# A change to a kernel

A Trainium2 kernel in Tile. Each change is traced through the code before it is run; then its result is given, and at the end why.

## The inputs

From the reference program:

~~~python
D_MODEL = 1024
BATCH = 1
SEQ = 512
DEPTH = 1
RET_HEADS = D_MODEL // 256
RET_QK_DIM = D_MODEL
RET_V_DIM = 2 * D_MODEL
RET_HEAD_QK = RET_QK_DIM // RET_HEADS
RET_HEAD_V = RET_V_DIM // RET_HEADS
RET_CHUNK = 128
ROPE_BASE = 10000.0
GN_EPS = 1e-5
CONV_DIM = D_MODEL
CONV_WIDTH = 31
LN_EPS = 1e-5
RMS_EPS = 1e-6
IN_SPLITS = (RET_QK_DIM, RET_QK_DIM, RET_V_DIM, RET_V_DIM, CONV_DIM, CONV_DIM, CONV_DIM, D_MODEL, D_MODEL)
IN_WIDTH = sum(IN_SPLITS)
MEM_LEN = 256
EPS = 1e-6
HEAD_DIM = 64
ATTN_WIDTH = D_MODEL // 2
ATTN_Q_HEADS = ATTN_WIDTH // HEAD_DIM
ATTN_KV_HEADS = 2
ATTN_REP = ATTN_Q_HEADS // ATTN_KV_HEADS
KV_WIDTH = ATTN_KV_HEADS * HEAD_DIM
WINDOW = 128
ATTN_BLOCK = 128
SGU_WIDTH = D_MODEL - ATTN_WIDTH
SGU_GROUP_DIM = 64
SGU_GROUPS = SGU_WIDTH // SGU_GROUP_DIM
SGU_CHUNK = 128
IN_WIDTH_2 = ATTN_WIDTH + 2 * KV_WIDTH + 2 * SGU_WIDTH
X_HEADS = 4
X_HEAD_DIM = D_MODEL // X_HEADS
N_GROUPS = 4
EXPERTS_PER_GROUP = 8
TOP_K = 2
MOE_BLOCK = 256
def setup_inputs(seed=0):
    out = dict(first_inputs(seed))
    for name, value in second_inputs(seed + 1).items():
        if name != "x":
            out[name + "_2"] = value
    return out
def setup_inputs(seed=0):
    import zlib
    import numpy as np
    out = dict(_drawn_inputs(seed))
    spreads = {}
    factors = {'conv_b': 4.25,
     'conv_ln_g': 4.19,
     'conv_ln_b': 8.0,
     'post_norm_g': 3.744,
     'q_norm_2': 2.953,
     'attn_sinks_2': 4.419,
     'sgu_norm_2': 4.14,
     'out_norm_sgu_2': 2.86,
     'norm_cross_2': 6.414,
     'norm_mem_2': 5.247,
     'cq_norm_2': 5.503,
     'ck_norm_2': 5.935,
     'norm_ffn_2': 8.0}
    for name, (base, spread) in spreads.items():
        noise = np.random.default_rng([zlib.crc32(name.encode()), seed]).standard_normal(out[name].shape)
        drawn = base * np.exp(spread * noise) if base else spread * noise
        out[name] = __import__('jax').numpy.asarray(drawn.astype(out[name].dtype))
    for name, factor in factors.items():
        out[name] = (out[name] * factor).astype(out[name].dtype)
    return out
~~~

## The kernel

This version passes the check below. Parts that the changes do not touch are left out, as marked.

~~~python
import math
from collections import deque
from contextlib import ExitStack
import numpy as np
import concourse.bass as bass
import concourse.tile as tile
from concourse import mybir
F32 = mybir.dt.float32
F32R = mybir.dt.float32r
I32 = mybir.dt.int32
BF16 = mybir.dt.bfloat16
U32 = mybir.dt.uint32
AF = mybir.ActivationFunctionType
OP = mybir.AluOpType
AX = mybir.AxisListType
PSUM = bass.MemoryType.PSUM
DRAM = bass.MemoryType.DRAM
T, D = 512, 1024
KT = D // 128
NT = T // 128
TWO_PI = 2.0 * math.pi
PI_C1 = 6.28125
PI_C2 = round((TWO_PI - PI_C1) * 2.0 ** 19) / 2.0 ** 19
PI_C3 = TWO_PI - PI_C1 - PI_C2
PI_F = 3.1415925
C_TRI, C_SGU, C_BAND, C_IOTA, C_FREQ, C_M0, C_M1, C_RR, C_E32, C_PIX, C_G32, C_PAD = (
    0, 128, 256, 512, 576, 577, 578, 580, 644, 676, 678, 710)
C_N = 750
CAP = 64
# ... lines 30 to 53 left out
V_SPEC = [("pre_norm_g", 8), ("conv_b", 8), ("conv_ln_g", 8), ("conv_ln_b", 8), ("norm_mem_2", 8),
          ("b_ada", 24), ("ck_norm_2", 2), ("c", 8), ("post_norm_g", 8), ("norm_ffn_2", 8)]
V_OFF = {}
# ... lines 57 to 60 left out
V_N = _o
R_SPEC = ["q_norm_2", "k_norm_2", "attn_sinks_2", "sgu_norm_2", "cq_norm_2"]
# ... lines 63 to 78 left out
class Ring:
    def __init__(self):
        self.slots, self.i = [], 0
    def add(self, *tiles):
        self.slots.append(tiles)
    def next(self):
        self.i += 1
        t = [p.tile(shape, dtype, name=name) for p, name, shape, dtype in self.slots[(self.i - 1) % len(self.slots)]]
        return t if len(t) > 1 else t[0]
def build(tc, I, out):
    nc = tc.nc
    V, A, G, PE = nc.vector, nc.scalar, nc.gpsimd, nc.tensor
    es = ExitStack()
    def pool(name, **kw):
        return tc.tile_pool(name=name, bufs=kw.pop("bufs", 1), reuse_waits="tile", **kw)
# ... lines 94 to 96 left out
    dp = es.enter_context(tc.tile_pool(name="scratch", bufs=1, space=DRAM))
    sp = es.enter_context(pool("small", bufs=4))
    wp = es.enter_context(pool("wring"))
    def ps():
        return pp.tile([128, 512], F32, name="ps")
    psx = [ps]
    raws, wsp = Ring(), Ring()
    RAW, HALF = [128, 4, 512], [128, 1024]
    for j in range(3):
        raws.add((wp, f"raw{j}", RAW, F32))
    def wsp_add(*pn):
        wsp.add(*[(p, n, HALF, F32R) for p, n in pn])
    for j in range(4):
        wsp_add((wp, f"wh{j}"), (wp, f"wl{j}"))
    def mm(o, l, r, start, stop):
        PE.matmul(o, l, r, start=start, stop=stop)
    def mm3(o, ah, al, bh, bl, start, stop):
        mm(o, al, bh, start, False)
        mm(o, ah, bl, False, False)
        mm(o, ah, bh, False, stop)
    def split(hi, lo, src, E=V):
        A.copy(hi, src)
        E.tensor_sub(lo, src, hi.bitcast(F32))
    bgq = deque()
    def bg(n):
        for _ in range(n):
            if bgq:
                bgq.popleft()()
    def wload(parts, k0, nk=4):
        r = raws.next()
        c = 0
        for ap in parts:
            n = ap.shape[1]
            nc.sync.dma_start(r[:, :nk, c:c + n],
                              ap[k0 * 128:(k0 + nk) * 128, :].rearrange("(k p) n -> p k n", p=128))
            c += n
        return r, c
    def wsplit(src, n=512, E=V):
        w = [t.rearrange("p (k n) -> p k n", k=2)[:, :, :n] for t in wsp.next()]
        split(w[0], w[1], src, E)
        return w
    lo_engine = [V]
    def chunks(parts, kt):
        for k0 in range(0, kt, 4):
            r, n = wload(parts, k0)
            for s in range(2):
                yield k0 + 2 * s, *wsplit(r[:, 2 * s:2 * s + 2, :n], n, lo_engine[0]), n
# ... lines 144 to 156 left out
    def proj_a(parts, xh, xl, kt, nbg=0, tiles=NT):
        b = [ps() for _ in range(tiles)]
        for k0, wh, wl, n in chunks(parts, kt):
            for m in range(tiles):
                c = slice(m * 128, m * 128 + 128)
                for j in range(2):
                    k = k0 + j
                    mm3(b[m][:, :n], xh[:, k, c], xl[:, k, c], wh[:, j, :n], wl[:, j, :n], k == 0, k == kt - 1)
            bg(nbg)
        return b
    cst = cp.tile([128, C_N], F32, name="cst")
    ident = cp.tile([128, 128], F32, name="ident")
    nc.scalar.dma_start(ident, I["ident"])
    mhalf = cp.tile([128, 32], F32, name="mhalf")
    V.memset(mhalf, -0.5)
    onesf = cp.tile([128, 128], F32, name="onesf")
    V.memset(onesf, 1.0)
    def rstd(o, ss, n, eps):
        V.tensor_scalar(o, ss, 1.0 / n, eps, OP.mult, OP.add)
        w = o.shape[1]
        G.tensor_tensor(o, o, mhalf[:, :w], op=OP.pow)
    def transpose(o, i):
        PE.transpose(o, i, ident[:i.shape[0], :i.shape[0]])
    p1 = ExitStack()
    hp = p1.enter_context(pool("h"))
    hH = hp.tile([128, KT, T], F32R, name="hH")
    hL = hp.tile([128, KT, T], F32R, name="hL")
    cosT = hp.tile([128, T], F32, name="cosT")
    sinT = hp.tile([128, T], F32, name="sinT")
    kscr = dp.tile([128, 2048], F32, name="kscr")
    vscr = dp.tile([128, 2048], F32, name="vscr")
    xscr = dp.tile([T, D], F32, name="xscr")
    slots = [dp.tile([CAP * 32, 2], F32, name=f"slots{m}") for m in range(NT)]
    p0 = ExitStack()
    zp = p0.enter_context(pool("p0", side="right"))
    memt = zp.tile([128, 2, D], F32, name="memt")
    for m in range(2):
        nc.sync.dma_start(memt[:, m, :], I["mem_2"][0, m * 128:(m + 1) * 128, :])
    vec = cp.tile([128, V_N], F32, name="vec")
    nc.scalar.dma_start(vec, I["vec"])
    def vcol(n, j):
        o = V_OFF[n] + j
        return vec[:, o:o + 1]
    junk = zp.tile([128, D], F32, name="junk")
    mH = zp.tile([128, KT, 256], F32R, name="mH")
    mL = zp.tile([128, KT, 256], F32R, name="mL")
    def mem_transposes(k2):
        b = ps()
        for j in range(2):
            for m in range(2):
                transpose(b[:, j * 256 + m * 128:j * 256 + m * 128 + 128],
                          memt[:, m, (2 * k2 + j) * 128:(2 * k2 + j + 1) * 128])
        return b
    def mem_features(k2, b):
        for j in range(2):
            k = 2 * k2 + j
            s = slice(j * 256, j * 256 + 256)
            A.activation(mH[:, k, :], b[:, s], AF.Copy, scale=vcol("norm_mem_2", k))
            V.scalar_tensor_tensor(mL[:, k, :], b[:, s], vcol("norm_mem_2", k), mH[:, k, :].bitcast(F32),
                                   op0=OP.mult, op1=OP.subtract)
    ssm = sp.tile([128, 2], F32, name="ssm")
    rsm = sp.tile([128, 2], F32, name="rsm")
    rsm2 = sp.tile([128, 2], F32, name="rsm2")
    def mem_scales():
        for m in range(2):
            A.activation(junk, memt[:, m, :], AF.Square, accum_out=ssm[:, m:m + 1])
        rstd(rsm, ssm, D, 1e-6)
        V.tensor_mul(rsm2, rsm, rsm)
    xt = zp.tile([128, NT, D], F32, name="xt")
    def x_load(m):
        nc.sync.dma_start(xt[:, m, :], I["x"][0, m * 128:(m + 1) * 128, :])
    ssx = sp.tile([128, 4], F32, name="ssx")
    rsx = sp.tile([128, 4], F32, name="rsx")
    adar = {}
    def ada_load(j, q):
        r = zp.tile([128, 4, 512], F32, name="adar", bufs=3)
        for i in range(2):
            c = i * D + j * 256
            nc.sync.dma_start(r[:, :, i * 256:i * 256 + 256],
                              I["w_ada"][0, q * 512:q * 512 + 512, c:c + 256].rearrange("(k p) n -> p k n", p=128))
        adar[j, q] = r
    ada_loads = deque((j, q) for j in range(4) for q in range(2))
    def ada_next(n):
        for _ in range(n):
            if ada_loads:
                ada_load(*ada_loads.popleft())
    def features(j):
        macc = zp.tile([128, 512], F32, name="macc", bufs=2)
# ... lines 245 to 257 left out
        modc = sp.tile([128, 4], F32, name="modc")
# ... lines 259 to 261 left out
        msc = sp.tile([128, 2], F32, name="msc")
        V.scalar_tensor_tensor(msc, modc[:, 2:], 1.0, vec[:, pg:pg + 2], op0=OP.add, op1=OP.mult)
        for i in range(2):
# ... lines 265 to 268 left out
            h32 = zp.tile([128, T], F32, name="h32", bufs=2)
# ... lines 270 to 279 left out
        def load(k0):
            if nraw[0] == 0:
                r = raws.next()
                for s in (0, 2):
                    nc.sync.dma_start(r[:, s:s + 2], w[s * 128:s * 128 + 256, :].rearrange("(k p) n -> p k n", p=128))
            else:
                r, n = wload([w], k0)
            nraw[0] += 1
            if nraw[0] > 1 and early:
                early.popleft()()
            return r
# ... lines 291 to 303 left out
    def key_norm(bk):
        ss = sp.tile([128, 4], F32, name="ssk")
# ... lines 306 to 309 left out
        rs = sp.tile([128, 4], F32, name="rsk")
# ... lines 311 to 315 left out
        for m in range(2):
            kn = zp.tile([128, 2, 256], F32, name="kn", bufs=2)
# ... lines 318 to 321 left out
    def key_store(nb, kns):
        kS = zp.tile([128, 2, 2, 256], F32, name="kS")
        for m in range(2):
            b = ps()
            for h in range(2):
                for dt in range(2):
                    transpose(b[:, (dt * 2 + h) * 128:(dt * 2 + h) * 128 + 128], kns[m][:, h, dt * 128:dt * 128 + 128])
            for dt in range(2):
                A.activation(kS[:, :, dt, m * 128:m * 128 + 128],
                             b[:, dt * 256:dt * 256 + 256].rearrange("p (h t) -> p h t", h=2),
                             AF.Copy, scale=vcol("ck_norm_2", dt))
        G.dma_start(kscr[:, nb * 1024:nb * 1024 + 1024], kS.rearrange("p a b c -> p (a b c)"))
    def value_store(nb, bv):
        for m in range(2):
            vS = zp.tile([128, 512], F32, name="vS", bufs=2)
            A.activation(vS, bv[m], AF.Copy, scale=rsm[:, m:m + 1])
            G.dma_start(vscr[:, m * D + nb * 512:m * D + nb * 512 + 512], vS)
    ck, cv_ = I["w_ck_2"], I["w_cv_2"]
    EN = mybir.EngineType
# ... lines 341 to 358 left out
    W = I["w_in"][0]
# ... lines 360 to 363 left out
    pos = zp.tile([128, T], I32, name="pos")
    nc.sync.dma_start(pos, I["positions"].to_broadcast([128, T]))
    ang = zp.tile([128, T], F32, name="ang")
    V.tensor_copy(ang, pos)
    V.tensor_scalar(ang, ang, cst[:, C_FREQ:C_FREQ + 1], None, OP.mult)
    nn = zp.tile([128, T], F32, name="nn")
# ... lines 370 to 378 left out
    cw = hp.tile([128, KT, 31], F32, name="cw")
# ... lines 380 to 383 left out
    ya = yp.tile([128, KT, T], F32, name="ya")
    p3 = ExitStack()
    rp = p3.enter_context(pool("ret", side="right"))
    ascr = dp.tile([128, KT, T], F32, name="ascr")
    csum = yp.tile([128, T], F32, name="csum")
    def conv_half(hf):
        bu = proj_b([W[:, 7168 + hf * 512:7168 + hf * 512 + 512]], hH, hL, KT) if hf else conv_gate
        sg = rp.tile([128, NT, 512], F32, name="zs")
# ... lines 392 to 394 left out
        for m in range(4):
            k = hf * 4 + m
            ap = rp.tile([128, 30 + T], F32, name=f"apad{m}")
# ... lines 398 to 400 left out
            def tap(j, k=k, ap=ap, st=st):
                if j == 0:
                    st["o"] = rp.tile([128, T], F32, name="cvo", bufs=2)
                    V.tensor_scalar(st["o"], ap[:, 0:T], cw[:, k, 0:1], vcol("conv_b", k), OP.mult, OP.add)
                else:
                    V.scalar_tensor_tensor(st["o"], ap[:, j:j + T], cw[:, k, j:j + 1], st["o"], op0=OP.mult, op1=OP.add)
                if j == 30:
                    if k == 0:
                        V.tensor_copy(csum, st["o"])
                    else:
                        V.tensor_add(csum, csum, st["o"])
                    G.dma_start(ascr[:, k, :], st["o"])
            for j in range(31):
                bgq.append(lambda j=j, tap=tap: tap(j))
    def transposes(h, y):
        yH = rp.tile([128, 4, T], F32R, name="yH")
        yL = rp.tile([128, 4, T], F32R, name="yL")
        for it in range(NT):
            b = ps()
            for f in range(4):
                transpose(b[:, f * 128:f * 128 + 128], y[it][:, f * 128:f * 128 + 128])
            s = slice(it * 128, it * 128 + 128)
            bb = b.rearrange("p (f t) -> p f t", f=4)
            A.copy(yH[:, :, s], bb)
            V.tensor_sub(yL[:, :, s], bb, yH[:, :, s].bitcast(F32))
        return yH, yL
    def ret_out(h, yH, yL, nbg):
        for nb in range(2):
            b = proj_b([I["w_ret_out"][0, h * 512:(h + 1) * 512, nb * 512:nb * 512 + 512]], yH, yL, 4, nbg)
            for m in range(4):
                k = nb * 4 + m
                if h == 0:
                    A.copy(ya[:, k, :], b[m])
                else:
                    V.tensor_add(ya[:, k, :], b[m], ya[:, k, :])
    NBG = 4
    conv_half(0)
    prev = None
    for h in range(4):
        dec = rp.tile([128, T], F32, name="dec", bufs=1)
# ... lines 441 to 445 left out
        for a in range(2):
            rH = rp.tile([128, 2, T], F32R, name=f"rH{a}")
            rL = rp.tile([128, 2, T], F32R, name=f"rL{a}")
            for s in range(2):
                t1 = rp.tile([128, T], F32, name="t1", bufs=2)
                t2 = rp.tile([128, T], F32, name="t2", bufs=2)
# ... lines 452 to 465 left out
        vH = rp.tile([128, NT, 512], F32R, name="vH")
        vL = rp.tile([128, NT, 512], F32R, name="vL")
        for m in range(NT):
            split(vH[:, m, :], vL[:, m, :], b[m])
        SH, SL = [], []
        for jt in range(NT):
# ... lines 472 to 476 left out
            s32 = rp.tile([128, T], F32, name="t1", bufs=2)
            V.tensor_mul(s32[:, :n], b[:, :n], dec[:, :n])
            sH = rp.tile([128, n], F32R, name=f"sH{jt}")
            sL = rp.tile([128, n], F32R, name=f"sL{jt}")
# ... lines 481 to 486 left out
        zs = rp.tile([128, NT, 512], F32, name="zs")
# ... lines 488 to 490 left out
        for it in range(NT):
# ... lines 492 to 495 left out
            st = sp.tile([128, 6], F32, name="bnst")
            V.bn_stats(st, b)
            mv = sp.tile([128, 2], F32, name="bnmv")
            V.bn_aggr(mv, st)
            rs = sp.tile([128, 1], F32, name="bnrs")
            rstd(rs, mv[:, 1:2], 1, 1e-5)
            o = rp.tile([128, 512], F32, name="t2", bufs=2)
# ... lines 503 to 505 left out
    def col(c0, nb):
        return [W[:, c0 + nb * 512:c0 + nb * 512 + 512]]
    def gate_a(nb, tiles):
        b = proj_b(col(9216, nb), hH, hL, KT, NBG)
        for m in range(4):
            A.activation(tiles[m], b[m], AF.Sigmoid)
    def quads(*names):
        r = []
        for n in names:
            t = rp.tile([128, 4 // len(names), T], F32, name=n)
            r += [t[:, j, :] for j in range(4 // len(names))]
        return r
# ... lines 518 to 530 left out
    for k in range(KT):
        t = xp.tile([128, T], F32, name=f"cv{k}")
        nc.sync.dma_start(t, ascr[:, k, :])
        cv.append(t)
    sgb = xp.tile([128, KT, T], F32, name="sgb")
    def gate_b(nb):
        b = proj_b(col(10240, nb), hH, hL, KT, 1)
        for m in range(4):
            A.activation(sgb[:, nb * 4 + m, :], b[m], AF.Sigmoid)
    gacc = xp.tile([128, D], F32, name="gacc")
    def ada_gate(k2):
        r = xp.tile([128, 2, D], F32, name="adg")
        G.dma_start(r, I["w_ada"][0, k2 * 256:k2 * 256 + 256, 2048:].rearrange("(k p) n -> p k n", p=128))
        for j in range(2):
            if k2 == 0 and j == 0:
                V.tensor_scalar(gacc, r[:, j], vcol("c", 0), None, OP.mult)
            else:
                V.scalar_tensor_tensor(gacc, r[:, j], vcol("c", 2 * k2 + j), gacc, op0=OP.mult, op1=OP.add)
    for k2 in range(4):
        bgq.append(lambda k2=k2: ada_gate(k2))
    gcol = cp.tile([128, 8], F32, name="gcol")
    def gate_col():
        b = ps()
        for j in range(8):
            mm(b[:, j:j + 1], gacc[:, j * 128:j * 128 + 128], onesf[:, :1], True, True)
        V.tensor_add(gcol, b[:, :8], vec[:, V_OFF["b_ada"] + 16:V_OFF["b_ada"] + 24])
        V.tensor_mul(gcol, gcol, vec[:, V_OFF["post_norm_g"]:V_OFF["post_norm_g"] + 8])
    mups = ps()
    mm(mups, onesf, csum, True, True)
    gate_b(0)
    mu = xp.tile([128, T], F32, name="mu")
    V.tensor_scalar(mu, mups, 1.0 / D, None, OP.mult)
    sqs = xp.tile([128, T], F32, name="sqs")
    for k in range(KT):
# ... lines 565 to 567 left out
        else:
            sq = xp.tile([128, T], F32, name="sq", bufs=2)
# ... lines 570 to 572 left out
    for m in range(NT):
        mm(b[:, m:m + 1], sqs[:, m * 128:m * 128 + 128], onesf[:, :1], True, True)
    rsl = sp.tile([128, 4], F32, name="rsl")
    rstd(rsl, b[:, :4], D, 1e-5)
    gate_b(1)
    b = ps()
    for m in range(NT):
        mm(b[:, m * 128:m * 128 + 128], rsl[:, m:m + 1].to_broadcast([128, 128]), ident, True, True)
    for k in range(KT):
        V.tensor_mul(cv[k], cv[k], b)
        A.activation(cv[k], cv[k], AF.Silu, scale=vcol("conv_ln_g", k), bias=vcol("conv_ln_b", k))
    cH = xp.tile([128, KT, T], F32R, name="cH")
    cL = xp.tile([128, KT, T], F32R, name="cL")
    for nb in range(2):
        b = proj_b(col(8192, nb), hH, hL, KT)
        for m in range(4):
            k = nb * 4 + m
            zt = xp.tile([128, T], F32, name="sq", bufs=2)
# ... lines 591 to 595 left out
    gH = hp.tile([128, KT, T], F32R, name="hH")
    gL = hp.tile([128, KT, T], F32R, name="hL")
# ... lines 598 to 611 left out
    jk = lp.tile([128, 512], F32, name="jk")
    xi_ = [0]
    def xslot(shape, dtype=F32R):
        xi_[0] += 1
        return lp.tile(shape, dtype, name=f"X{(xi_[0] - 1) % 5}")
    two = {"gain": 0, "xs": 0}
    def alt(n, shape=(128, D)):
        two[n] += 1
        return lp.tile(list(shape), F32, name=f"{n}{two[n] % 2}")
    def gain(ap):
        g = alt("gain")
        G.dma_start(g, ap.to_broadcast([128, D]))
        return g
    def block(parts, kt=KT):
        return list(chunks(parts, kt))
    def tile_mm(ws, xh, xl, o):
        n = ws[0][3]
        kt = 2 * len(ws)
        for k0, wh, wl, _ in ws:
            for j in range(2):
                k = k0 + j
                mm3(o[:, :n], xh(k), xl(k), wh[:, j, :n], wl[:, j, :n], k == 0, k == kt - 1)
    def xtile(xs):
        xT = xslot([128, 2, KT, 128])
        for hf in range(2):
            b = psx[0]()
            for j in range(4):
                k = hf * 4 + j
                transpose(b[:, j * 128:j * 128 + 128], xs[:, k * 128:k * 128 + 128])
            bb = b.rearrange("p (k t) -> p k t", k=4)
            A.copy(xT[:, 0, hf * 4:hf * 4 + 4, :], bb)
            V.tensor_sub(xT[:, 1, hf * 4:hf * 4 + 4, :], bb, xT[:, 0, hf * 4:hf * 4 + 4, :].bitcast(F32))
        return xT
    def norm_tile(x, g):
        xs = alt("xs")
        ss = sp.tile([128, 1], F32, name="ss1")
        A.activation(xs, x, AF.Square, accum_out=ss)
        rs = sp.tile([128, 1], F32, name="rs1")
        rstd(rs, ss, D, 1e-6)
        V.scalar_tensor_tensor(xs, x, rs, g, op0=OP.mult, op1=OP.mult)
        return xs
    gb = alt("gain")
    for nb in range(2):
        b = ps()
        for j in range(4):
            mm(b[:, j * 128:j * 128 + 128], gcol[:, nb * 4 + j:nb * 4 + j + 1].to_broadcast([128, 128]), ident, True, True)
        A.copy(gb[:, nb * 512:nb * 512 + 512], b)
    xr = [lp.tile([128, D], F32, name=f"xr{m}") for m in range(NT)]
    ssy = sp.tile([128, NT, 2], F32, name="ssy", bufs=1)
    g_mix = gain(I["norm_mix_2"].unsqueeze(0))
    xn, xT = [], []
    for nb in range(2):
        ws = block([I["w_out"][0, :, nb * 512:nb * 512 + 512]])
        s = slice(nb * 512, nb * 512 + 512)
        for m in range(NT):
            b = ps()
            tile_mm(ws, lambda k: gH[:, k, m * 128:m * 128 + 128], lambda k: gL[:, k, m * 128:m * 128 + 128], b)
            if nb == 1 and m > 1:
                xT.append(xtile(xn[m - 2]))
            A.copy(xr[m][:, s], b)
            A.activation(jk, b, AF.Square, accum_out=ssy[:, m, nb:nb + 1])
            if nb == 1:
                xi = lp.tile([128, D], F32, name=f"X{4 - m % 3}")
                G.dma_start(xi, I["x"][0, m * 128:(m + 1) * 128, :])
                s1 = sp.tile([128, 1], F32, name="ss1")
                V.tensor_add(s1, ssy[:, m, 0:1], ssy[:, m, 1:2])
                rs = sp.tile([128, 1], F32, name="rs1")
# ... lines 679 to 688 left out
    def pmm():
        return pq.tile([128, 512], F32, name="pmm", bufs=3)
    def psc():
        return pq.tile([128, 512], F32, name="psc", bufs=2)
    def ptr():
        return pq.tile([128, 512], F32, name="ptr", bufs=2)
    def ppv():
        return pq.tile([128, 512], F32, name="ppv", bufs=1)
    psx[0] = ptr
    rows = ap_.tile([128, 904], F32, name="rows")
    G.dma_start(rows, I["rows"].to_broadcast([128, 904]))
    qg, kg, sink, sgn = rows[:, :64], rows[:, 64:128], rows[:, 128:136], rows[:, 136:648]
    sgb = ap_.tile([128, 8], F32, name="sgb")
    G.dma_start(sgb, I["sgbt"])
    sgw = ap_.tile([128, 8, 128], F32, name="sgw")
# ... lines 704 to 707 left out
    def bc(ap, n):
        return ap.unsqueeze(2).to_broadcast([128, ap.shape[1], n])
    W2 = I["w_in_2"]
    kT = ap_.tile([128, 2, 2, NT, 128], F32R, name="kT")
    vS = ap_.tile([128, NT, 128], F32, name="vS")
# ... lines 713 to 715 left out
    for s in range(2):
        w = [t.rearrange("p (k n) -> p k n", k=4) for t in wsp.next()]
        split(w[0], w[1], r[:, 4 * s:4 * s + 4, :], V)
        wkv.append(w)
    ws = block([W2[:, :512]])
    def xk(m):
        return (lambda k: xT[m][:, 0, k, :]), (lambda k: xT[m][:, 1, k, :])
    def head_norm(b, nh, g, o, perm):
        A.activation(jk[:, :nh * 64], b, AF.Square)
        ss = sp.tile([128, 8], F32, name="ss8")[:, :nh]
        V.tensor_reduce(ss, jk[:, :nh * 64].rearrange("p (h d) -> p h d", h=nh), AX.X, OP.add)
        rs = sp.tile([128, 8], F32, name="rs8")[:, :nh]
        rstd(rs, ss, 64, 1e-6)
        V.tensor_mul(o, b.rearrange("p (h d) -> p h d", h=nh), bc(rs, 64))
        V.tensor_mul(o, o, g[:, None, :].to_broadcast([128, nh, 64]))
    qb = []
    def kv_tile(m):
        b = psc() if m < 2 else pmm()
        for k in range(KT):
            w = wkv[k // 4]
            mm3(b[:, :256], xT[m][:, 0, k, :], xT[m][:, 1, k, :], w[0][:, k % 4], w[1][:, k % 4], k == 0, k == KT - 1)
        kn = ap_.tile([128, 2, 64], F32, name="kn", bufs=3)
        head_norm(b[:, :128], 2, kg, kn, False)
        A.copy(vS[:, m, :], b[:, 128:256])
        return kn
    def kv_keys(m, kn):
        bt = ptr()
        transpose(bt[:, :128], kn.rearrange("p h d -> p (h d)"))
        for s in range(2):
            mk = cst[:, C_M0 + s:C_M0 + s + 1]
            A.activation(kT[:, 0, s, m, :], bt[:, :128], AF.Copy, scale=mk)
            V.scalar_tensor_tensor(kT[:, 1, s, m, :], bt[:, :128], mk, kT[:, 0, s, m, :].bitcast(F32),
                                   op0=OP.mult, op1=OP.subtract)
    at = []
    sinkp = sink.rearrange("p (s j) -> p j s", s=2)
    def q_mm(m):
        b = pmm()
        tile_mm(ws, *xk(m), b)
        return b
    def attend(m, b):
        qn = ap_.tile([128, 2, 4, 64], F32, name="qn")
        head_norm(b, 8, qg, qn.rearrange("p s j d -> p (s j) d"), True)
        qj = ap_.tile([128, 4, 2, 64], F32, name="qj")
# ... lines 759 to 762 left out
        qT = ap_.tile([128, 2, 4, 128], F32R, name="qT")
# ... lines 764 to 770 left out
        P = ap_.tile([128, 4, 2, 256], F32, name="P")
        mx = sp.tile([128, 4, 2], F32, name="mx")
# ... lines 773 to 779 left out
        nm = sp.tile([128, 4, 2], F32, name="nm")
        V.tensor_tensor(nm, mx, sinkp, OP.max)
        es_ = sp.tile([128, 4, 2], F32, name="es")
# ... lines 783 to 785 left out
        sm = sp.tile([128, 4, 2], F32, name="sm")
        bo = ppv()
        for j in range(4):
# ... lines 789 to 794 left out
            PT = ap_.tile([128, 512], F32, name="PT", bufs=1)
# ... lines 796 to 799 left out
            for s in range(2):
                for q in range(nbk):
                    mm(bo[:, (s * 4 + j) * 64:(s * 4 + j) * 64 + 64],
                       PT[:, (s * nbk + q) * 128:(s * nbk + q) * 128 + 128],
                       vS[:, m0 + q, s * 64:s * 64 + 64], q == 0, q == nbk - 1)
        V.tensor_add(sm, sm, es_)
        V.reciprocal(sm, sm)
        t = ap_.tile([128, 8, 64], F32, name=f"at{m}")
        smh = sp.tile([128, 2, 4], F32, name="smh")
# ... lines 809 to 812 left out
    def products(m):
        kns.append(kv_tile(m))
        qs.append(q_mm(m))
    products(0)
    products(1)
    for m in range(NT):
# ... lines 819 to 822 left out
        if m < 2:
            products(m + 2)
    ws = block([W2[:, 768:1280]])
    us = []
    for m in range(NT):
        b = pmm()
        tile_mm(ws, *xk(m), b)
        u = ap_.tile([128, 512], F32, name=f"u{m}")
        A.activation(u, b, AF.Gelu_apprx_tanh)
        us.append(u)
    ws = block([W2[:, 1280:1792]])
    g_out = alt("gain")
    G.dma_start(g_out, I["onorm"].to_broadcast([128, D]))
    mT = []
    for m in range(NT):
        b = pmm()
        tile_mm(ws, *xk(m), b)
        vg = ap_.tile([128, 512], F32, name="qn")
        A.activation(vg, b, AF.Gelu_apprx_tanh)
        ss = sp.tile([128, 1], F32, name="ss1")
        A.activation(jk, vg, AF.Square, accum_out=ss)
        rs = sp.tile([128, 1], F32, name="rs1")
# ... lines 845 to 847 left out
        for g in range(8):
            mm(bo[:, g * 64:g * 64 + 64], sgw[:, g, :], vg[:, g * 64:g * 64 + 64], True, True)
        sg = ap_.tile([128, 8, 64], F32, name="qj")
        V.tensor_add(sg, bo.rearrange("p (g d) -> p g d", g=8), bc(sgb, 64))
        sg = sg.rearrange("p g d -> p (g d)")
        V.tensor_mul(sg, sg, us[m])
        ss = sp.tile([128, 2], F32, name="ss2")
        A.activation(jk, at[m], AF.Square, accum_out=ss[:, 0:1])
        A.activation(jk, sg, AF.Square, accum_out=ss[:, 1:2])
        rs = sp.tile([128, 2], F32, name="rs2")
# ... lines 858 to 861 left out
        mT.append(xtile(xs))
    def out_proj(w, xTs, nb, before=None, after=None):
        s = slice(nb * 512, nb * 512 + 512)
        ws = block([w[:, s]])
        for m in range(NT):
            b = pmm()
            tile_mm(ws, lambda k: xTs(m, 0, k), lambda k: xTs(m, 1, k), b)
            if before:
                before(m)
            V.tensor_add(xr[m][:, s], b, xr[m][:, s])
            if after:
                after(m)
    xn, xT = [], []
    g_crs = gain(I["norm_cross_2"].unsqueeze(0))
    mTs = lambda m, l, k: mT[m][:, l, k, :]
    out_proj(I["w_out_2"], mTs, 0)
    out_proj(I["w_out_2"], mTs, 1, lambda m: xT.append(xtile(xn[m - 2])) if m > 1 else None,
             lambda m: xn.append(norm_tile(xr[m], g_crs)))
    p5.close()
    p5 = ExitStack()
# ... lines 882 to 884 left out
    kT = ap_.tile([128, 4, 2, 256], F32, name="kT")
    nc.sync.dma_start(kT.rearrange("p h d m -> p (h d m)"), kscr)
    vS = ap_.tile([128, 2, D], F32, name="vS")
    nc.sync.dma_start(vS.rearrange("p a b -> p (a b)"), vscr)
    cqg = ap_.tile([128, 256], F32, name="cqg")
    G.dma_start(cqg, I["rows"][:, 648:].to_broadcast([128, 256]))
    oT = []
    for nb in range(2):
        ws = block([I["w_cq_2"][:, nb * 512:nb * 512 + 512]])
        for m in range(NT):
            b = pmm()
            tile_mm(ws, *xk(m), b)
            if nb == 0 and m < 2:
                xT.append(xtile(xn[m + 2]))
            ss = sp.tile([128, 2], F32, name="ss2")
            for h in range(2):
                A.activation(jk[:, :256], b[:, h * 256:h * 256 + 256], AF.Square, accum_out=ss[:, h:h + 1])
            rs = sp.tile([128, 2], F32, name="rs2")
            rstd(rs, ss, 256, 1e-6)
            qn = ap_.tile([128, 512], F32, name="qn", bufs=2)
# ... lines 905 to 910 left out
            qT = ap_.tile([128, 4, 128], F32, name="qT", bufs=2)
            A.copy(qT.rearrange("p j t -> p (j t)"), bt)
            bs = psc()
            for h in range(2):
                for dt in range(2):
                    mm(bs[:, h * 256:h * 256 + 256], qT[:, 2 * h + dt, :], kT[:, 2 * nb + h, dt, :], dt == 0, dt == 1)
            nm = sp.tile([128, 2], F32, name="nm2")
            V.tensor_reduce(nm, bs.rearrange("p (h t) -> p h t", h=2), AX.X, OP.max)
            V.tensor_scalar(nm, nm, -0.0625, None, OP.mult)
            P = ap_.tile([128, 2, 256], F32, name="P", bufs=2)
            sm = sp.tile([128, 2], F32, name="sm2")
# ... lines 922 to 931 left out
            PT = ap_.tile([128, 512], F32, name="PT", bufs=2)
            V.tensor_copy(PT, bt)
            bo = ppv()
            for h in range(2):
                for dt in range(2):
                    c = slice((2 * h + dt) * 128, (2 * h + dt) * 128 + 128)
                    f0 = (2 * nb + h) * 256 + dt * 128
                    for q in range(2):
                        mm(bo[:, c], vS[:, q, f0:f0 + 128], PT[:, (h * 2 + q) * 128:(h * 2 + q) * 128 + 128],
                           q == 0, q == 1)
            bb = bo.rearrange("p (k t) -> p k t", k=4)
            if nb == 0:
                o = op_.tile([128, 2, 4, 128], F32R, name=f"oT{m}")
# ... lines 945 to 952 left out
    trib = mp.tile([128, 256], BF16, name="trib")
# ... lines 954 to 961 left out
    def mt_(name, *shape, dtype=F32):
        return mp.tile([128, *shape], dtype, name=name)
    def bcm(ap, n):
        return ap[:, None, :].to_broadcast([128, NT, n])
# ... lines 966 to 984 left out
    NE = 4
    iota64 = cst[:, None, C_IOTA:C_IOTA + 64].to_broadcast([128, NE, 64])
    def one_hot(o, m, places, E=V):
        ne = places.shape[1]
        E.tensor_tensor(o[:, m, :ne], iota64[:, :ne], bc(places, 64), OP.is_equal)
    def r_norm(m):
        x = xr[m]
        nc.scalar.dma_start(out[m * 128:m * 128 + 128, :], x)
        xs = alt("xs")
        ss = sp.tile([128, 1], F32, name="ss1")
        A.activation(xs, x, AF.Square, accum_out=ss)
        rt[m].update(xs=xs, ss=ss)
    def r_transpose(m):
        x = xr[m]
        h32 = mp.tile([128, KT, 128], F32, name="OH", bufs=2)
        for hf in range(2):
            b = ptr()
            for j in range(4):
                k = hf * 4 + j
                transpose(b[:, j * 128:j * 128 + 128], x[:, k * 128:k * 128 + 128])
            bb = b.rearrange("p (k t) -> p k t", k=4)
            A.copy(h32[:, hf * 4:hf * 4 + 4, :], bb)
        rt[m].update(h32=h32)
    def r_rstd(m):
        rt[m]["rs"] = sp.tile([128, 1], F32, name="rs1")
        rstd(rt[m]["rs"], rt[m]["ss"], D, 1e-6)
    def by_feature(ap):
        return ap.rearrange("t (c p k) -> t c k p", c=2, k=4)
    def tiles(ap):
        return ap.rearrange("t (c k p) -> t c k p", c=2, k=4)
    def r_scale(m):
        A.activation(tiles(rt[m]["xs"]), by_feature(xr[m]), AF.Copy, scale=rt[m]["rs"])
    def r_gain(m):
        V.tensor_mul(rt[m]["xs"], rt[m]["xs"], g_ffn)
        nc.scalar.dma_start(xscr[m * 128:m * 128 + 128, :], rt[m]["xs"])
    def r_high(m):
        h = xslot([128, 2, D])
        A.copy(h[:, 0], rt[m]["xs"])
        hm.append(h)
    def r_low(m):
        V.tensor_sub(hm[m][:, 1], rt[m]["xs"], hm[m][:, 0].bitcast(F32))
    def r_logits(m):
        b = rb[0][:, m * 40:m * 40 + 40]
        for k in range(KT):
            mm(b, rt[m]["h32"][:, k, :], wr[:, k, :], k == 0, k == KT - 1)
        rt[m].update(b=b)
    def r_choice(m):
# ... lines 1032 to 1043 left out
        if m == 0:
            V.tensor_copy(pre_[:, m], Mb[:, m])
        elif m < NT - 1:
            V.tensor_add(pre_[:, m], pre_[:, m - 1], Mb[:, m])
    def r_place(m):
        b = rb[0][:, 160 + m * 32:192 + m * 32]
        if m:
            mm(b, trib[:, 128:], pre_[:, m - 1], True, False)
        mm(b, trib[:, :128], Mb[:, m], m == 0, True)
        rt[m].update(p=b)
    def r_place2(m):
        V.scalar_tensor_tensor(pm1[:, m], rt[m]["p"], 1.0, Mb[:, m], op0=OP.add, op1=OP.mult)
    def oTs(m, l, k):
        return oT[(k // 4) * 4 + m][:, l, k % 4, :]
    out_proj(I["w_co_2"], oTs, 0)
    ws = block([I["w_co_2"][:, 512:]])
    k = raws.i % 3
    for n in ("pre0", "pre1"):
# ... lines 1062 to 1067 left out
    for e in range(33):
        w1 = [("w1", e, c) for c in range(4)] if e < 32 else []
        w3 = [("w3", e, c) for c in range(4)] if e < 32 else []
        w2 = [("w2", e - 1, c) for c in range(4)] if e else []
        pieces += w1 + (w3 + w2 if e == 31 else w3[:2] + w2[:2] + w3[2:] + w2[2:])
    split_of, raw_of = {}, {}
    def piece_load(i):
        n, e, c = pieces[i]
        r = raws.next()
        w = I[n + "_2"][e]
        if n == "w2":
            r = r.rearrange("p (k a) b -> p k (a b)", k=2)
            if i >= len(pieces) - 8:
# ... lines 1081 to 1084 left out
            for j in range(2):
                raw_of[i + j] = r[:, j, :].rearrange("p (k n) -> p k n", k=2)
        else:
            nc.sync.dma_start(r, w[c * 256:c * 256 + 512, :].rearrange("(p k) n -> p k n", p=128))
            for j in range(2):
                raw_of[i + j] = r[:, 2 * j:2 * j + 2, :]
    def piece_hi(i):
        split_of[i] = [t.rearrange("p (k n) -> p k n", k=2) for t in wsp.next()]
        A.copy(split_of[i][0], raw_of[i])
    def piece_lo(i, E):
        E.tensor_sub(split_of[i][1], raw_of[i], split_of[i][0].bitcast(F32))
    for i in (0, 2, 4):
        piece_load(i)
# ... lines 1098 to 1101 left out
    def pget(n):
        return banks[n]()
    class Gather:
        def __init__(self, places, metas, gcol, ne, xget, OH=None):
            self.places, self.metas, self.gcol, self.ne, self.OH, self.k = places, metas, gcol, ne, OH, 0
            self.begun = deque()
            self.xg = [xget() for e in range(ne)]
        def start(self):
            if self.OH is None:
                self.OH = mp.tile([128, NT, NE, 64], F32R, name="OH", bufs=2)
                for m in range(NT):
                    one_hot(self.OH, m, self.places[:, m])
        def sums(self, b, k, tiles):
            w = self.ne * 64
            for l in range(2):
                for m in tiles:
                    mm(b[:, l * w:l * w + w], self.rows(k, l, m), self.OH[:, m, :self.ne], m == 0, m == NT - 1)
        def begin(self, k, bank):
            for l in range(2):
                for m in range(NT - 2):
                    if l == m == 0:
                        mm(bank, self.rows(k, l, m), self.OH[:, 0:NT + 1:NT].rearrange("p a e s -> p a (e s)"), True, False)
                    else:
                        self.more(bank, k, l, m)
            self.begun.append(bank)
        def rows(self, k, l, m):
            return hm[m][:, l, k * 128:k * 128 + 128]
        def more(self, bank, k, l, m, stop=False):
            mm(bank[:, l * 256:l * 256 + 256], self.rows(k, l, m), self.OH[:, m], False, stop)
        def step(self, n=1):
            ne, OH = self.ne, self.OH
# ... lines 1133 to 1149 left out
        def finish(self):
            ne, OH = self.ne, self.OH
            b = pget("pg")
            for e in range(ne):
                for m in range(NT):
                    mm(b[:64, e * 64:e * 64 + 34], OH[:, m, e, :].bitcast(F32), self.metas[:, m], m == 0, m == NT - 1)
            bb = b[:64, :ne * 64].rearrange("p (e c) -> p e c", e=ne)
            mg = mp.tile([128, NE], F32, name="mg", bufs=2)
            for l in range(2):
                V.tensor_copy(mg[l * 64:l * 64 + 64, :ne], b[:64, self.gcol:self.gcol + (ne - 1) * 65 + 1:65])
            trash = cst[:64, C_PIX + 1:C_PIX + 2]
            ix = mp.tile([64, NE], F32, name="ix", bufs=2)
            V.tensor_scalar(ix[:, :ne], bb[:, :, 1], trash, None, OP.mult)
            V.tensor_scalar(ix[:, :ne], ix[:, :ne], trash, -1.0, OP.subtract, OP.mult)
            V.tensor_add(ix[:, :ne], ix[:, :ne], bb[:, :, 0])
            ii = mp.tile([64, NE], I32, name="ii", bufs=2)
            V.tensor_copy(ii[:, :ne], ix[:, :ne])
            self.mg, self.ii = mg, ii
# ... lines 1168 to 1170 left out
    def group(g, OH=None):
        return Gather(pm1[:, :, g * NE:g * NE + NE], meta, 2 + g * NE, NE, xgs.next, OH)
    def co(m, b, part):
        for k0, wh, wl, _ in ws[2 * part:2 * part + 2]:
            for j in range(2):
                k = k0 + j
                mm3(b, oTs(m, 0, k), oTs(m, 1, k), wh[:, j], wl[:, j], k == 0, k == KT - 1)
    def r_add(m, b):
        V.tensor_add(xr[m][:, 512:], b, xr[m][:, 512:])
# ... lines 1180 to 1224 left out
    OH0 = mp.tile([128, NT + 1, NE, 64], F32R, name="OH", bufs=2)
# ... lines 1226 to 1284 left out
    def places():
        w32 = late_[:, 384:].rearrange("p (m e) -> p m e", m=NT)
        V.tensor_sub(el, Mb, o2)
        for c, o in enumerate((el, o2)):
            V.tensor_mul(w32, o, pm1)
            V.tensor_reduce(pqv[:, :, c], w32, AX.X, OP.add)
        V.tensor_scalar(pen, pqv, float(CAP), float(1 << 20), OP.is_gt, OP.mult)
        V.tensor_scalar(pqv, pqv, 32.0, -32.0, OP.mult, OP.add)
        V.tensor_add(pqv, pqv, gi[:, :, :2])
        V.tensor_add(pqv, pqv, pen)
        V.tensor_copy(pi, pqv)
    def table():
        for c, o in enumerate((gs, ge)):
            V.tensor_scalar(dat[:, :, c, 0], meta[:, :, 0], 1.0, None, OP.add)
            V.tensor_copy(dat[:, :, c, 1], o)
        for c in range(2):
            for m in range(NT):
                G.indirect_dma_start(out=slots[m], out_offset=bass.IndirectOffsetOnAxis(ap=pi[:, m, c:c + 1], axis=0),
                                     in_=dat[:, m, c, :], in_offset=None, bounds_check=CAP * 32 - 1, oob_is_err=False)
    def table_back():
        for m in range(NT):
            G.dma_start(rows[:64, 1, m * CAP:m * CAP + CAP], slots[m].rearrange("(s e) v -> s (e v)", e=32))
    def table_sum():
        t = rows[:64, 1, 512:512 + CAP]
        V.tensor_reduce(t, rows[:64, 1, :NT * CAP].rearrange("p (m v) -> p v m", m=NT), AX.X, OP.add)
        t = t.rearrange("p (e v) -> p e v", v=2)
        for l in range(2):
            V.tensor_copy(tg[l * 64:l * 64 + 64], t[:, :, 1])
        u = rows[:64, 1, 640:672]
        V.tensor_scalar(u, t[:, :, 0], 0.0, float(1 << 20), OP.is_equal, OP.mult)
        V.scalar_tensor_tensor(u, t[:, :, 0], 1.0, u, op0=OP.subtract, op1=OP.add)
        V.tensor_copy(ti[:64], u)
    def up(b, x, k0, w):
        for j in range(2):
            k = k0 + j
            mm(b, x[:, k, :], w[1][:, j, :], k == 0, False)
            mm(b, x[:, k, :], w[0][:, j, :], False, k == KT - 1)
    def up_whole(b, x, k0, w):
        for j in range(2):
            k = k0 + j
            mm(b, x[:, k, :].bitcast(F32), w[:, j, :], k == 0, k == KT - 1)
    def whole(i):
        n, e, c = pieces[i]
        return n == "w1" and (c == 2 or e == 0 and c == 3)
    def down(yb, hd, f, w):
        for q in range(2):
            mm(yb[q], hd[:, f], w[1][:, q, :], f == 0, False)
            mm(yb[q], hd[:, f], w[0][:, q, :], False, f == 3)
    def add_parts(b, aS, q):
        for f in range(4):
            c = (q * 4 + f) * 64
            mm(b[:, c:c + 64], aS[:, q, f // 2 * 256 + f % 2:f // 2 * 256 + 256:2], cst[:, C_RR:C_RR + 64], True, True)
    def hidden(b):
        t = mp.tile([128, 256], F32, name="hs", bufs=2)
        A.activation(t, b[:, :256], AF.Silu)
        V.tensor_mul(t, t, b[:, 256:])
        hd = mp.tile([128, 4, 128], F32R, name="hd", bufs=2)
        t = t.rearrange("p (f s) -> p f s", f=4)
        split(hd[:, :, :64], hd[:, :, 64:], t)
        return hd
    def combine(yb, gate, idx, y=None):
        if y is None:
            y = lp.tile([128, D], F32, name="xs0")
        for q in range(2):
            c = slice(q * 512, q * 512 + 512)
            A.activation(y[:64, c], yb[q][:64], AF.Copy, scale=gate[:64])
            V.scalar_tensor_tensor(y[:64, c], yb[q][64:], gate[64:], y[:64, c], op0=OP.mult, op1=OP.add)
        G.indirect_dma_start(out=out, out_offset=bass.IndirectOffsetOnAxis(ap=idx[:, :1], axis=0),
                             in_=y[:64, :], in_offset=None, bounds_check=T - 1, oob_is_err=False,
                             compute_op=OP.add)
    p6 = ExitStack()
# ... lines 1356 to 1361 left out
    late = {}
    def after(i, d, f):
        late.setdefault(i + d, []).append(f)
    def prepare(i):
        if i % 2 == 0:
            if raws.i == 8 and len(raws.slots) == 8:
                for j in (1, 2, 3):
                    raws.add((lp, f"X{j}", RAW, F32))
            if raws.i == 11 and len(raws.slots) == 11:
                p6.close()
                raws.slots, raws.i = raws.slots[:5] + raws.slots[7:], 0
# ... lines 1373 to 1377 left out
            piece_load(i)
        if not whole(i):
            piece_hi(i)
            piece_lo(i, V)
    def s_copy1(e):
        st[e]["aS"] = lp.tile([128, 2, 512], F32, name="gain0")
        A.copy(st[e]["aS"][:, 0], st[e]["w1"])
    def s_add1(e):
        st[e]["b"] = pget("ph")
        add_parts(st[e]["b"], st[e]["aS"], 0)
    def s_copy3(e):
        A.copy(st[e]["aS"][:, 1], st[e]["w3"])
    def s_add3(e):
        add_parts(st[e]["b"], st[e]["aS"], 1)
    def s_hidden(e):
        st[e]["hd"] = hidden(st[e]["b"])
    def s_combine(e):
        y = xgs.next().rearrange("p k t -> p (k t)").bitcast(F32) if e == 31 else None
        if e < NE:
            gate, ids = g0.mg[:, e:e + 1], g0.ii[:, e:e + 1]
        else:
            gate, ids = tg[:, e:e + 1], ti[:64, e:e + 1]
        combine(st[e]["y"], gate, ids, y)
    def fetch(o, ids):
        G.indirect_dma_start(out=o, out_offset=None, in_=xscr, in_offset=bass.IndirectOffsetOnAxis(ap=ids, axis=0),
                             bounds_check=T - 1, oob_is_err=False)
    def turn(x):
        b = pget("pg")
        for k in range(KT):
            transpose(b[:, k * 64:k * 64 + 64], x[:, k * 128:k * 128 + 128])
        return b.rearrange("p (k s) -> p k s", k=KT)
    def parts(b, xg):
        A.copy(xg[:, :, :64], b)
        V.tensor_sub(xg[:, :, 64:], b, xg[:, :, :64].bitcast(F32))
    def s_fetch(e):
        fetch(rows[:64, e % 2], ti[:64, e:e + 1])
    def s_turn(e):
        st[e]["xb"] = turn(rows[:64, e % 2])
    def s_parts(e):
        st[e]["xg"] = xgs.next()
        parts(st[e]["xb"], st[e]["xg"])
    late_ = lp.tile([128, 512], F32, name="jk")
    cnt, exb = late_[:32, :128], late_[:32, 128:256]
    npre = mp.tile([128, 33], F32, name="npre")
    nblk = mp.tile([128, 1], I32, name="nblk")
    def blocks():
        b = pget("pg")
        for m in range(NT):
            mm(b[:32, :128], Mb[:, m], trib[:, 128:], m == 0, m == NT - 1)
        V.tensor_copy(cnt, b[:32, :128])
        V.tensor_scalar(exb, cnt, float(CAP), None, OP.is_gt)
        for j in range(2, T // CAP):
            V.scalar_tensor_tensor(exb, cnt, float(j * CAP), exb, op0=OP.is_gt, op1=OP.add)
    def blocks_before():
        b = pget("pg")
        mm(b[:, :33], exb, cst[:32, C_TRI:C_TRI + 33], True, True)
        V.tensor_copy(npre, b[:, :33])
        V.tensor_copy(nblk, npre[:, 32:33])
    done = 6
    for i, (n, e, c) in enumerate(pieces):
        look = 5 if i < 8 else 4 if i < len(pieces) - 10 else 3
        while done < len(pieces) and done < i + look:
            prepare(done)
            done += 1
        g = g0
        s_ = st[e]
        if e < NE:
            s_["xg"] = g.xg[e]
        if i in (1, 2):
            g.step(2)
        if i == 3:
            places()
            gates()
        if i == 4:
            rows = lp.tile([128, 2, D], F32, name="X4")
            G.memset(rows[:64], 0.0)
            table()
        if i == 11:
            g.finish()
            table_back()
        if i == 18:
            table_sum()
        if n != "w2":
            if c == 0:
                s_[n] = pget("pa")
            if whole(i):
                up_whole(s_[n], s_["xg"], 2 * c, raw_of[i])
            else:
                up(s_[n], s_["xg"], 2 * c, split_of.pop(i))
        else:
            if c == 0:
                s_["y"] = [pget("pg" if e == 31 else "py") for _ in range(2)]
            down(s_["y"], s_["hd"], c, split_of.pop(i))
        raw_of.pop(i)
        if c == 3:
            if n == "w1":
                after(i, 1, lambda e=e: s_copy1(e))
                after(i, 2, lambda e=e: s_add1(e))
            elif n == "w3":
                d = (1, 2, 3) if e < 31 else (0, 1, 3)
                after(i, d[0], lambda e=e: s_copy3(e))
                after(i, d[1], lambda e=e: s_add3(e))
                after(i, d[2], lambda e=e: s_hidden(e))
            else:
                after(i, 1 if e < 31 else 0, lambda e=e: s_combine(e))
        if n == "w3" and e == 1 and c == 3:
            after(i, 1, blocks)
            after(i, 5, blocks_before)
        if n == "w1" and e < 32:
            if c == 1 and NE <= e + 1 < 32:
                after(i, 0, lambda e=e: s_turn(e + 1))
                after(i, 1, lambda e=e: s_parts(e + 1))
            if c == 3 and NE <= e + 2 < 32:
                after(i, 0, lambda e=e: s_fetch(e + 2))
        for f in late.pop(i, ()):
            f()
    p8.close()
    jt = mp.tile([128, 1], F32, name="jt")
    V.memset(jt, 0.0)
    blk = mp.tile([128, 4], F32, name="cur")
    curi = mp.tile([128, 1], I32, name="curi")
    sel = mp.tile([128, 32], F32, name="sel")
    sl2 = mp.tile([128, 32], F32, name="sl2")
    pl = mp.tile([128, NT, 1], F32, name="pl")
    mt2 = mp.tile([128, NT, 34], F32, name="mt2")
    t32 = late_[:, 256:384].rearrange("p (m e) -> p m e", m=NT)
    V.tensor_copy(mt2, meta)
    _, (nv,) = nc.values_load_multi_w_load_instructions(nblk[0:1, 0:1], min_val=0, max_val=T * 2 // CAP)
    with tc.For_i(0, nv, 1):
# ... lines 1507 to 1527 left out
        parts(turn(rows[:64, 0]), ga.xg[0])
        w1, w3, w2 = (I[n][bass.ds(ev, 1)].rearrange("o k n -> (o k) n") for n in ("w1_2", "w3_2", "w2_2"))
        aS = lp.tile([128, 2, 512], F32, name="gain0")
        b = pget("ph")
        for q, w in enumerate((w1, w3)):
            a = pget("pa")
            for k0 in (0, 4):
# ... lines 1535 to 1539 left out
            add_parts(b, aS, q)
        hd = hidden(b)
        yb = [pget("py") for _ in range(2)]
        for f in (0, 2):
            r = raws.next().rearrange("p (k a) b -> p k (a b)", k=2)
            nc.sync.dma_start(r, w2[f * 128:f * 128 + 256, :].rearrange("(p k) n -> p k n", p=128))
            for j in range(2):
                down(yb, hd, f + j, wsplit(r[:, j, :].rearrange("p (k n) -> p k n", k=2)))
        combine(yb, ga.mg[:, 0:1], ga.ii[:, 0:1])
    p6.close(); pps2.close(); p4.close(); es.close()
_INS = ["x", "positions", "w_ada", "w_in", "w_ret_out", "w_conv_out", "w_out", "mem_2", "norm_mix_2", "w_in_2",
        "w_out_2", "norm_cross_2", "w_cq_2", "w_ck_2", "w_cv_2", "w_co_2", "w1_2", "w3_2", "w2_2"]
def kernel(**inputs):
    import concourse.bacc as _bacc
    from concourse.bass_utils import run_bass_kernel_spmd as _run
    nc = _bacc.Bacc("TRN2", target_bir_lowering=False, num_devices=1)
    data = {name: np.ascontiguousarray(inputs[name]) for name in _INS}
    data.update(layouts(inputs))
    data["cst"], data["dec"] = const_tables()
    arrays, args = {}, {}
    for name, a in data.items():
        arrays[f"in_{name}_dram"] = a
        args[name] = nc.dram_tensor(f"in_{name}_dram", a.shape, mybir.dt.from_np(a.dtype), kind="ExternalInput").ap()
    out = nc.dram_tensor("out_0_dram", (T + CAP, D), F32, kind="ExternalOutput").ap()
# ... lines 1564 to 1568 left out
~~~

## The check

Each version is built for the chip and then run in the instruction-level simulator with its race detector on. The run must end, and the outputs must be finite and agree with the reference within bounds. A version can fail by a data race, a semaphore race, a deadlock, NaN or inf, wrong values, a read of memory that it has not written, or a refusal by the build. The simulator fills memory that was never written with NaN and refuses most reads of bytes that still belong to an earlier tile. Tile gives a tile its slot at its first write; tiles of one tag take their slots in the order in which the code first writes them, while other ready work may be reordered; a deadlock over slots is found when the kernel is built.

## Change 1, to the kernel above

~~~diff
--- before.py
+++ after.py
@@ -1325,11 +1325,15 @@
             mm(b, x[:, k, :].bitcast(F32), w[:, j, :], k == 0, k == KT - 1)
     def whole(i):
         n, e, c = pieces[i]
-        return n == "w1" and (c == 2 or e == 0 and c == 3)
+        return n == "w1" and (c == 2 or e == 0 and c == 3) or n == "w2" and e == 31 and c > 1
     def down(yb, hd, f, w):
         for q in range(2):
             mm(yb[q], hd[:, f], w[1][:, q, :], f == 0, False)
             mm(yb[q], hd[:, f], w[0][:, q, :], False, f == 3)
+    def down_whole(yb, hd, fs, ws):
+        for q in range(2):
+            for f, w in zip(fs, ws):
+                mm(yb[q], hd[:, f].bitcast(F32), w[:, q, :], False, f == 3)
     def add_parts(b, aS, q):
         for f in range(4):
             c = (q * 4 + f) * 64
@@ -1455,7 +1459,7 @@
         if i == 11:
             g.finish()
             table_back()
-        if i == 18:
+        if i == 24:
             table_sum()
         if n != "w2":
             if c == 0:
@@ -1467,8 +1471,12 @@
         else:
             if c == 0:
                 s_["y"] = [pget("pg" if e == 31 else "py") for _ in range(2)]
-            down(s_["y"], s_["hd"], c, split_of.pop(i))
-        raw_of.pop(i)
+            if not whole(i):
+                down(s_["y"], s_["hd"], c, split_of.pop(i))
+            elif c == 3:
+                down_whole(s_["y"], s_["hd"], (2, 3), (raw_of[i - 1], raw_of[i]))
+        if not (n == "w2" and e == 31 and c == 2):
+            raw_of.pop(i)
         if c == 3:
             if n == "w1":
                 after(i, 1, lambda e=e: s_copy1(e))
@@ -1488,7 +1496,7 @@
                 after(i, 0, lambda e=e: s_turn(e + 1))
                 after(i, 1, lambda e=e: s_parts(e + 1))
             if c == 3 and NE <= e + 2 < 32:
-                after(i, 0, lambda e=e: s_fetch(e + 2))
+                after(i, 1 if e == 2 else 0, lambda e=e: s_fetch(e + 2))
         for f in late.pop(i, ()):
             f()
     p8.close()
~~~

### Trace

1. Hunks in diff order.
 - `whole(i)` also becomes true for w2 pieces of expert 31 with c = 2 and c = 3.
 - `down_whole` is new. It issues PE matmuls into `yb[q]`, with stationary `hd[:, f].bitcast(F32)` and moving `w[:, q, :]`.
 - `table_sum()` moves from i = 18 to i = 24. It touches `rows[:64, 1]`, `tg` and `ti`.
 - The w2 branch skips `down` for whole pieces and calls `down_whole` at c = 3 with `raw_of[i - 1]` and `raw_of[i]`. The pop of `raw_of` is skipped at c = 2 of expert 31's w2.
 - The `s_fetch` for e = 2 goes from distance 0 to distance 1.

2. Piece numbers. Round e = 0 gives w1 at 0-3 and w3 at 4-7. Round e = 1 gives w1 at 8-11, w3 at 12, 13, w2 of expert 0 at 14, 15, w3 at 16, 17 and w2 at 18, 19. Round e therefore starts at 8 + 12(e - 1): e = 2 at 20, e = 3 at 32, e = 31 at 368. Round 31 is w1 368-371, w3 372-375, w2 of expert 30 at 376-379. Round 32 is w2 of expert 31 at 380-383. There are 384 pieces. The newly whole ones are 382 and 383.

3. Is `ti` read before it is written? The first fetch needs `NE <= e + 2`, so e = 2, expert 4, at the w1 piece with c = 3, i = 23. With distance 1 it is queued under key 24. In trip 24 `table_sum()` stands before the matmuls, and `late.pop(i, ())` runs at the trip's end. `V.tensor_copy(ti[:64], u)` is therefore written in program order before `fetch(rows[:64, 0], ti[:64, 4:5])`, and Tile orders the DMA behind the copy. Had only `table_sum` moved, the fetch at 23 would have read unwritten `ti`; the last hunk closes exactly that.

4. Does anything else read `tg` or `ti` in trips 18 to 23? `s_combine(0)` comes after piece 19, at trip 20, and takes `g0.mg` and `g0.ii` because e < NE. Expert 4's combine is far later. `blocks` at 18 and `blocks_before` at 22 use `Mb`, `trib`, `cnt`, `exb` and `npre`. No such reader is printed.

5. Is `rows[:64, 1]` overwritten before the later `table_sum`? Its writers are `table_back` (trip 11) and `s_fetch` of an odd expert. The first odd one is expert 5, from e = 3 at i = 35, after 24. Fetch 4 writes `rows[:64, 0]`. Its reader is `s_turn(4)`, queued at w1 e = 3 c = 1, i = 33, nine trips after the fetch. The scratch columns 512:576 and 640:672 of half 1 are also clear of the 256 columns that `table_back` fills. The content is intact at 24.

6. Does a pool close between 18 and 24 take `tg` or `ti` with it? `prepare` calls `p6.close()` when `raws.i == 11` with 11 slots. If `raws.i` counts from zero at the first piece, that is the load of piece 22, made in trip 19, which is inside the new gap. The allocation of `tg` and `ti` is left out. However, `s_combine` reads `tg[:, e:e + 1]` and `fetch` reads `ti` for experts up to 31 in the passing code, long after that close. Living in p6, they would have been used after the close there already. `rows` is in `lp`, which p6 does not hold. The move crosses the close without touching a p6 tile that is seen.

7. What do the raw pieces hold for w2? `piece_load` sets `raw_of[i + j] = r[:, j, :].rearrange("p (k n) -> p k n", k=2)`, so each is [128, 2, 512] F32, with index k selecting the column half. `w[:, q, :]` is [128, 512], the same shape and half that `down` takes from `w[0][:, q, :]`. The DMA lines for the last eight pieces are left out; the split path read the same views from the same bytes, through `A.copy(split_of[i][0], raw_of[i])`. So contents are settled by that former reader.

8. Are the matmul operands legal? `hd[:, f]` is [128, 128] F32R, bitcast to F32, and `w` is F32, so both sides are fp32. The output is 512 fp32 columns, one bank, as the Trainium skill's PSUM page allows. `up_whole` is the same combination, `x[:, k, :].bitcast(F32)` against a raw F32 slice, in a group also filled by F32R matmuls (w1 c = 0, 1, 3 with c = 2 whole).

9. Accumulation flags for `y` of expert 31. At i = 380, f = 0, `down` starts each bank with `f == 0` on w[1]. At 381 f = 1 adds. At 382 nothing is issued. At 383 `down_whole` runs q = 0 with f = 2 (start False, stop False) and f = 3 (stop True), then q = 1 alike. Each bank gets one start. By the skill's PSUM page, a matmul without the first flag accumulates where bits are set, and f = 0 set all 512 columns over 128 partitions. All four f are present exactly once.

10. Values. `down` summed hd times (w_lo + w_hi); now hd times w. The rows :64 and 64: still hold the hi and lo parts of hd, and `combine` adds them. f pairs with pieces by `zip((2, 3), (raw_of[382], raw_of[383]))`, matching c = 2 and 3. The result is no coarser than the split form.

11. Lifetime of entries. Is `raw_of[382]` still present at 383? The pop is skipped when `n == "w2" and e == 31 and c == 2`, and at 383 only key 383 is popped, after use. `split_of` has no entry for 382 or 383, since `prepare` tests `if not whole(i)`, and no `split_of.pop` is reached for them.

12. Is the raw slot reused before the later read? Look is 3 here, so trip 380 prepares up to 382, and that `piece_load(382)` is the last. The next `raws.next()` is in the `For_i` body, after the matmuls at 383 in program order, and Tile makes any tile that takes the slot of piece 382 wait for them. The DMA into both j halves comes before the PE reads by Tile's tracking.

13. The `wsp` ring turns two fewer times. In the `For_i` body each trip uses 2 x 4 splits (if the left-out lines split as `chunks` does) plus 4 for w2. That covers all of a small ring at any phase, so no slot is newly entered because of the shift. How many slots the ring has is partly in left-out lines. Each slot tile is requested afresh through `p.tile`, and each split writes before its read.

14. Order with the tail. `s_hidden(31)` is queued at 375 + 3 = 378, so `hd` exists. `s_combine(31)` has distance 0 from 383 and runs after `down_whole` in the same trip. No later `hd` tile is requested before the loop, and the two "pg" banks have no other request between 380 and 383 in the printed lines.

15. Weighing: the riskiest new access is expert 4's fetch of `ti` in trip 24, closed by `table_sum()` standing ahead of `late.pop(i, ())`. Next is the deferred read of `raw_of[382]`, closed by the guarded pop and the absence of any later load before the matmuls at 383. The residual doubt lies in the left-out lines of `prepare` and `piece_load`. The forecast is that the version passes.

Verdict before the run: it passes the check (chance of passing: 90 in 100).

### Result

The version passed the check. It also gave the right result on a Trainium2 chip.

## Why change 1 passed

A near version read memory that it had not written, or went out of bounds:

~~~text
RuntimeError: Attempt to read data for sbuf tensor ti_8607 (id: 1056) accessed memory that's potentially conflicting with
  - vS_7364 (line 887, 
~~~

From that version to this one:

~~~diff
--- before.py
+++ after.py
@@ -1460,5 +1460,5 @@
             g.finish()
             table_back()
-        if i == 26:
+        if i == 24:
             table_sum()
         if n != "w2":
@@ -1497,5 +1497,5 @@
                 after(i, 1, lambda e=e: s_parts(e + 1))
             if c == 3 and NE <= e + 2 < 32:
-                after(i, 0, lambda e=e: s_fetch(e + 2))
+                after(i, 1 if e == 2 else 0, lambda e=e: s_fetch(e + 2))
         for f in late.pop(i, ()):
             f()
~~~

The easiest break was expert 4's first use of `ti`. For e = 2, c = 3, `s_fetch(4)` is registered in trip 23. `after(i, 1 if e == 2 else 0, ...)` runs it at the end of trip 24, after that trip's `table_sum()` has issued `V.tensor_copy(ti[:64], u)`. The deciding rule comes from the check: for most reads, bytes must be written under their own tile before they are read. Given that program order, Tile supplies the wait.

The near version called `table_sum()` at i = 26 and kept distance 0, so the fetch of trip 23 came before any printed write of `ti`. Its message names a read of `ti_8607` over bytes of `vS_7364`, an earlier tile. The reader is likely `ids` in `fetch(rows[:64, e % 2], ti[:64, e:e + 1])`; the message does not name the instruction. Moving the call to 24 with distance 0 would leave the same order; that variant is not run.

The delay is harmless: `s_turn(4)` runs in trip 33, and expert 5's fetch overwrites `rows[:64, 1]` only in trip 35.

The other change also holds: f = 0 and 1 open and extend both `y` banks, and `down_whole` adds f = 2 and 3 from `raw_of[382]` and `raw_of[383]`. The pop is withheld at c = 2.

The trace in hindsight. The forecast was right. Step 3 decided it and foresaw the near version's failure: the fetch in trip 23 precedes the write of `ti`. One list is false. Step 5 says of `rows[:64, 1]` "Its writers are `table_back` (trip 11) and `s_fetch` of an odd expert"; `G.memset(rows[:64], 0.0)` in trip 4 and the scratch writes of `table_sum` write there too. The memset precedes `table_back`, and the scratch is clear of the 256 columns that `table_back` fills, so the conclusion stands. Steps 6, 7, 12 and 13 leaned on left-out lines: where `ti` is allocated, the last loads, the ring's count. Step 13's small ring was a guess. The pass settles that these did no harm in the checked run; it does not show the count.

To carry over. When the write of an index table is moved later in a hand-scheduled loop, compute the trip of its first reader and the order within that trip, and check that the reader still follows the write.
